# A change to a kernel

A Trainium2 kernel in Tile for eight cores. Each change is traced through the code before it is run; then its result is given, and at the end why.

## The inputs

From the reference program:

~~~python
D_MODEL = 1024
BATCH = 1
SEQ = 256
DEPTH = 2
D_FF = 2816
GDN_HEADS = 8
GDN_DK = 128
GDN_DV = 128
GDN_CONV = 4
CHUNK = 64
CNV_CH = 1024
CNV_K = 31
W_Q = GDN_HEADS * GDN_DK
W_K = GDN_HEADS * GDN_DK
W_V = GDN_HEADS * GDN_DV
W_Z = GDN_HEADS * GDN_DV
W_BETA = GDN_HEADS
W_A = GDN_HEADS
W_GLU = 2 * CNV_CH
W_GATE = 2 * D_MODEL
SPLITS = [int(s) for s in np.cumsum([W_Q + W_K + W_V, W_Z, W_BETA, W_A, W_GLU])]
P_IN = W_Q + W_K + W_V + W_Z + W_BETA + W_A + W_GLU + W_GATE
RMS_EPS = 1e-6
LN_EPS = 1e-5
kernel_name = "hybrid_gdn_conformer_macaron_sandwich"
_drawn_inputs = setup_float32
def setup_float32(seed: int = 0) -> dict:
    key = jax.random.key(0)
    ks = iter(jax.random.split(key, 40))
    def nrm(shape, scale):
        return jax.random.normal(next(ks), shape, jnp.float32) * scale
    def gain(shape):
        return 1.0 + 0.02 * jax.random.normal(next(ks), shape, jnp.float32)
    L = DEPTH
    inp = {}
    inp["x"] = nrm((BATCH, SEQ, D_MODEL), 1.0)
    inp["ffn1_norm_pre"] = gain((L, D_MODEL))
    inp["ffn1_norm_post"] = gain((L, D_MODEL))
    inp["ffn1_w_in"] = nrm((L, D_MODEL, 2 * D_FF), D_MODEL ** -0.5)
    inp["ffn1_w_out"] = nrm((L, D_FF, D_MODEL), D_FF ** -0.5)
    inp["mix_norm_pre"] = gain((L, D_MODEL))
    inp["mix_norm_post"] = gain((L, D_MODEL))
    inp["mix_w_in"] = nrm((L, D_MODEL, P_IN), D_MODEL ** -0.5)
    inp["gdn_conv_w"] = nrm((L, GDN_CONV, W_Q + W_K + W_V), GDN_CONV ** -0.5)
    inp["gdn_a_log"] = jnp.log(jax.random.uniform(next(ks), (L, GDN_HEADS), jnp.float32, 1.0, 16.0))
    dt = jnp.exp(jax.random.uniform(next(ks), (L, GDN_HEADS), jnp.float32, np.log(1e-3), np.log(1e-1)))
    inp["gdn_dt_bias"] = dt + jnp.log(-jnp.expm1(-dt))
    inp["gdn_norm_w"] = gain((L, GDN_DV))
    inp["gdn_w_o"] = nrm((L, GDN_HEADS * GDN_DV, D_MODEL), (GDN_HEADS * GDN_DV) ** -0.5)
    inp["cnv_pw1_b"] = nrm((L, W_GLU), 0.02)
    inp["cnv_dw_w"] = nrm((L, CNV_K, CNV_CH), CNV_K ** -0.5)
    inp["cnv_dw_b"] = nrm((L, CNV_CH), 0.02)
    inp["cnv_ln_g"] = gain((L, CNV_CH))
    inp["cnv_ln_b"] = nrm((L, CNV_CH), 0.02)
    inp["cnv_w_o"] = nrm((L, CNV_CH, D_MODEL), CNV_CH ** -0.5)
    inp["cnv_b_o"] = nrm((L, D_MODEL), 0.02)
    inp["mix_w_out"] = nrm((L, D_MODEL, D_MODEL), D_MODEL ** -0.5)
    inp["ffn2_norm_pre"] = gain((L, D_MODEL))
    inp["ffn2_norm_post"] = gain((L, D_MODEL))
    inp["ffn2_w_in"] = nrm((L, D_MODEL, 2 * D_FF), D_MODEL ** -0.5)
    inp["ffn2_w_out"] = nrm((L, D_FF, D_MODEL), D_FF ** -0.5)
    return inp
def setup_float32(seed=0):
    import zlib
    import numpy as np
    out = dict(_drawn_inputs(seed))
    spreads = {}
    factors = {'ffn1_norm_post': 3.46,
     'mix_norm_post': 2.728,
     'gdn_norm_w': 10.726,
     'cnv_pw1_b': 3.37,
     'cnv_ln_g': 24.252,
     'cnv_ln_b': 23.626,
     'ffn2_norm_pre': 4.155,
     'ffn2_norm_post': 16.931,
     'cnv_b_o': 17.458}
    for name, (base, spread) in spreads.items():
        noise = np.random.default_rng([zlib.crc32(name.encode()), seed]).standard_normal(out[name].shape)
        drawn = base * np.exp(spread * noise) if base else spread * noise
        out[name] = __import__('jax').numpy.asarray(drawn.astype(out[name].dtype))
    for name, factor in factors.items():
        out[name] = (out[name] * factor).astype(out[name].dtype)
    return out
def setup_inputs():
    return {k: jnp.asarray(v).astype(jnp.bfloat16) for k, v in setup_float32(0).items()}
~~~

## The kernel

This version passes the check below. Lines that stand in the diff are not repeated here, as marked.

~~~python
import concourse.bass as bass
from concourse import mybir
F32 = mybir.dt.float32
BF = mybir.dt.bfloat16
I32 = mybir.dt.int32
AF = mybir.ActivationFunctionType
ALU = mybir.AluOpType
CORES = ("core_a", "core_b", "hbm")
GROUPS = [list(range(8))]
L = 2
NT = 128
T8 = NT // 8
BIG = 1.0e30
SILU_SET = "silu_and_others"
EXP_SET = "natural_log_exp_and_others"
def input_shard_spec():
    return {
        "ffn1_w_out": (None, CORES, None),
        "ffn2_w_out": (None, CORES, None),
        "gdn_w_o": (None, None, CORES),
        "cnv_w_o": (None, None, CORES),
        "mix_w_out": (None, CORES, None),
        "cnv_dw_w": (None, None, CORES),
        "cnv_dw_b": (None, CORES),
        "cnv_ln_g": (None, CORES),
        "cnv_ln_b": (None, CORES),
        "cnv_b_o": (None, CORES),
        "gdn_a_log": (None, CORES),
        "gdn_dt_bias": (None, CORES),
    }
def kernel(tc, ins, outs):
    from contextlib import ExitStack
    with ExitStack() as es:
        K(tc, ins, outs, es).run()
class K:
    def __init__(self, tc, ins, outs, es):
        self.tc, self.nc, self.ins, self.out = tc, tc.nc, ins, outs[0]
        self.es = es
        self.cp = es.enter_context(tc.sbuf_pool(name="const", bufs=1))
        self.wk = es.enter_context(tc.sbuf_pool(name="work", bufs=2))
        self.w1 = es.enter_context(tc.sbuf_pool(name="work1", bufs=1))
# ... lines 42 to 52 stand in the diff
        return self.mm.tile(shape, dt, name=f"pmm_{self.n}", tag="pmm")
# ... lines 54 to 71 stand in the diff
            inc = cc.remote_dma_broadcast_einops(dst, src, remote_sem=recv, repeat=pattern, **kw)
            cc.wait_inc(recv, inc, acquire=[dst])
    def alltoall(self, dst, src, pattern, g, **kw):
        with self.tc.collective(replica_groups=GROUPS, shared_outs=[dst], sems=1, stream=f"s{g}") as cc:
            (recv,) = cc.sems
            inc = cc.remote_dma_broadcast_einops(dst, src, remote_sem=recv, rearrange=pattern, **kw)
            cc.wait_inc(recv, inc, acquire=[dst])
    def load_x(self):
        nc, ins = self.nc, self.ins
        self.xtok = []
        for g in range(2):
            t = self.const([128, 1024], BF, f"xtok{g}")
            nc.sync.dma_start(out=t[:], in_=ins["x"][0, g * NT:(g + 1) * NT, :])
            self.xtok.append(t)
        self.xown = self.const([2 * T8, 1024], BF, "xown")
        for g in range(2):
            nc.scalar.dma_start(out=self.xown[g * T8:(g + 1) * T8, :],
                                in_=ins["x"][0, bass.ds(self.pid_a * T8 + g * NT, T8), :])
    def load_vectors(self):
        nc, ins, gp = self.nc, self.ins, self.nc.gpsimd
        pid = self.pid_p
        r1 = self.const([96, 128], BF, "rows1")
        self.norm_names = ["ffn1_norm_pre", "ffn1_norm_post", "mix_norm_pre", "mix_norm_post",
                           "ffn2_norm_pre", "ffn2_norm_post"]
        for i, n in enumerate(self.norm_names):
            gp.dma_start(out=r1[i * 16:(i + 1) * 16, :], in_=ins[n][:, :].rearrange("l (m p) -> (l m) p", p=128))
        r2 = self.const([100, 128], BF, "rows2")
        for s in range(3):
            gp.dma_start(out=r2[s * 8:(s + 1) * 8, :],
                         in_=ins["gdn_conv_w"][:, :, bass.ds(pid * 128 + s * 1024, 128)].rearrange("l t n -> (l t) n"))
        gp.dma_start(out=r2[24:86, :], in_=ins["cnv_dw_w"][:, :, :].rearrange("l t n -> (l t) n"))
        self.r2_at = {}
        for i, n in enumerate(["cnv_dw_b", "cnv_ln_g", "cnv_ln_b", "cnv_b_o"]):
            gp.dma_start(out=r2[86 + 2 * i:88 + 2 * i, :], in_=ins[n][:, :])
            self.r2_at[n] = 86 + 2 * i
        for i, n in enumerate(["pw_a", "pw_g"]):
            gp.dma_start(out=r2[94 + 2 * i:96 + 2 * i, :], in_=ins["cnv_pw1_b"][:, bass.ds(pid * 128 + i * 1024, 128)])
            self.r2_at[n] = 94 + 2 * i
        gp.dma_start(out=r2[98:100, :], in_=ins["gdn_norm_w"][:, :])
        self.r2_at["gdn_norm_w"] = 98
        ad = self.const([128, 2, 2], BF, "adcol")
# ... lines 113 to 150 stand in the diff
        return w, wba, wo[0], wo[1], t
    def build_consts(self):
        nc, gp = self.nc, self.nc.gpsimd
        idf = self.const([128, 128], F32, "identf")
        gp.memset(idf[:], 0.0)
        gp.affine_select(idf[:], idf[:], pattern=[[-1, 128]], compare_op=ALU.not_equal, fill=1.0, base=0, channel_multiplier=1)
        self.idf = idf
        self.idb = self.const([128, 128], BF, "identb")
        gp.tensor_copy(self.idb[:], idf[:])
        self.ones_mean = self.const([128, 128], BF, "ones_mean")
        gp.memset(self.ones_mean[:], 1.0 / 1024)
        self.ones_col = self.const([128, 1], BF, "ones_col")
# ... lines 163 to 168 stand in the diff
        gp.memset(zb[:], 0.0)
        self.zb = zb
        self.big1 = self.const([128, 128], BF, "big1")
        gp.affine_select(self.big1[:], zb[:], pattern=[[-1, 128]], compare_op=ALU.is_gt, fill=BIG, base=0, channel_multiplier=1)
        self.big2 = self.const([128, 128], BF, "big2")
        gp.affine_select(self.big2[:], zb[:], pattern=[[1, 128]], compare_op=ALU.is_ge, fill=-BIG, base=0, channel_multiplier=-1)
        mk = self.const([128, 7, 128], BF, "masks")
        gp.memset(mk[:], 0.0)
        for i in range(7):
            b = 1 << i
            v = mk[:, i, :].rearrange("p (n h b) -> p n h b", h=2, b=b)[:, :, 0, :]
            gp.memset(v, 1.0)
            nb = 128 // (2 * b)
            gp.affine_select(v, v, pattern=[[-2 * b, nb], [0, b]], compare_op=ALU.is_ge, fill=0.0, base=-b, channel_multiplier=1)
            gp.affine_select(v, v, pattern=[[2 * b, nb], [0, b]], compare_op=ALU.is_ge, fill=0.0, base=2 * b - 1, channel_multiplier=-1)
        self.masks = mk
    def build_vectors(self):
        nc, v = self.nc, self.nc.vector
        p1 = self.psm([128, 96], BF)
        nc.tensor.transpose(p1[:], self.r1[:], self.idb[0:96, 0:96])
        c1 = self.const([128, 6, 2, 8], F32, "cols1")
        v.tensor_copy(c1[:].rearrange("p a b c -> p (a b c)"), p1[:])
        for i in (1, 5):
            v.tensor_scalar(c1[:, i], c1[:, i], 0.5, None, op0=ALU.mult)
        self.nw = {n: c1[:, i] for i, n in enumerate(self.norm_names)}
        p2 = self.psm([128, 100], BF)
        nc.tensor.transpose(p2[:], self.r2[:], self.idb[0:100, 0:100])
# ... lines 196 to 202 stand in the diff
            dq = self.const([128, 3, 4, 128], BF, f"dq{l}")
            for s in range(3):
# ... lines 205 to 236 stand in the diff
        for m in range(8):
            nc.tensor.transpose(p[:, m, :], xn[:, m * 128:(m + 1) * 128], self.idb[:])
        h = self.work([128, 8, 128], BF, f"xc{g}")
        w = self.nw["ffn1_norm_pre"][:, 0, :]
        v.tensor_tensor(h[:], p[:], w.unsqueeze(2).to_broadcast([128, 8, 128]), op=ALU.mult)
        return [h[:, m, :] for m in range(8)]
    def own_x(self):
        nc, v = self.nc, self.nc.vector
        p = self.psm([128, 8, 2 * T8], BF)
        for m in range(8):
            nc.tensor.transpose(p[:, m, :], self.xown[:, m * 128:(m + 1) * 128], self.idb[0:2 * T8, 0:2 * T8])
        self.x = []
        for g in range(2):
            t = self.const([128, 8, T8], F32, f"x{g}")
            v.tensor_copy(t[:], p[:, :, g * T8:(g + 1) * T8])
            self.x.append(t)
    def ffn(self, h, w, wo, g):
        nc, v = self.nc, self.nc.vector
        hid = self.work([128, 3, NT], BF, "hid")
        for j in range(3):
            p = self.pmm([128, 2, NT])
            for half in range(2):
# ... lines 259 to 267 stand in the diff
            for m4 in range(4):
                m = hm * 4 + m4
                for j in range(3):
                    n = 128 if j < 2 else 96
                    nc.tensor.matmul(p[:, m4, :], wo[0:n, j, m * 128:(m + 1) * 128], hid[0:n, j, :], start=(j == 0), stop=(j == 2))
            self.evac_send(snd, p, hm, 1.0)
        return snd
    def evac_send(self, snd, p, hm, scale):
        o = snd[:, :, hm * 4:hm * 4 + 4, :]
        i = p[:].rearrange("p m (s t) -> p s m t", s=8)
        if hm == 0:
            self.nc.scalar.activation(o, i, AF.Copy, scale=scale)
        else:
            self.nc.vector.tensor_scalar(o, i, scale, None, op0=ALU.mult)
    def boundary(self, snd, g, l, post, pre, lpre):
        nc, v = self.nc, self.nc.vector
        rx = self.work([128, 8, 8 * T8], BF, f"xc{g}")
        self.alltoall(rx[:], snd[:].rearrange("p s m t -> p s (m t)"), "R p S f -> S p R f", g)
        pf = self.psm([128, 8, T8])
        for r in range(8):
            nc.tensor.matmul(pf[:].rearrange("p m t -> p (m t)"), self.idb[:], rx[:, r, :], start=(r == 0), stop=(r == 7))
        sq = self.work([128, 8, T8], BF, f"sq{g}")
        nc.scalar.activation(sq[:], pf[:], AF.Square)
        fw = self.work([128, 8, T8], F32, f"fw{g}")
        v.tensor_tensor(fw[:], pf[:], self.nw[post][:, l, :].unsqueeze(2).to_broadcast([128, 8, T8]), op=ALU.mult)
        r = self.rms(sq, g)
        x = self.x[g]
        v.tensor_tensor(fw[:], fw[:], r[:].unsqueeze(1).to_broadcast([128, 8, T8]), op=ALU.mult)
        v.tensor_tensor(x[:], x[:], fw[:], op=ALU.add)
        if pre is None:
            return None
        sq = self.work([128, 8, T8], BF, f"sq{g}")
        nc.scalar.activation(sq[:], x[:], AF.Square)
        xw = self.work([128, 8, T8], F32, f"fw{g}")
        v.tensor_tensor(xw[:], x[:], self.nw[pre][:, lpre, :].unsqueeze(2).to_broadcast([128, 8, T8]), op=ALU.mult)
        r = self.rms(sq, g)
        h = self.work([128, 8, T8], BF, f"hs{g}")
        v.tensor_tensor(h[:], xw[:], r[:].unsqueeze(1).to_broadcast([128, 8, T8]), op=ALU.mult)
        ev = self.work([128, 8, 8 * T8], BF, f"xc{g}")
        self.gather(ev[:], h[:].rearrange("p m t -> p (m t)"), "R p f -> S p R f", g)
        e = ev[:].rearrange("p r (m t) -> p r m t", m=8)
        return [e[:, :, m, :] for m in range(8)]
    def rms(self, sq, g):
        nc, v = self.nc, self.nc.vector
# ... lines 312 to 320 stand in the diff
        self.nc.gpsimd.memset(cq[:, :, 0:3], 0.0)
        cg = self.work([128, 30 + 2 * NT], BF, "cg")
        self.nc.gpsimd.memset(cg[:, 0:30], 0.0)
        return dict(l=l, cq=cq, cg=cg)
    def mix_decay(self, st, h, wba, g):
        nc, v, l = self.nc, self.nc.vector, st["l"]
        p2 = self.psm([2, 128])
        for k in range(8):
            nc.tensor.matmul(p2[:], wba[:, k, :], h[k], start=(k == 0), stop=(k == 7))
        ba = self.work([2, 128], F32, f"ba{g}")
# ... lines 331 to 347 stand in the diff
        nc.tensor.matmul(pc[:, 1:2], self.onesf[:], gc[:], start=True, stop=True)
        gcol = self.work([128, 3], F32, f"gcol{g}")
        v.tensor_copy(gcol[:, 0:1], pc[:, 0:1])
        v.tensor_scalar(gcol[:, 1:2], pc[:, 0:1], -1.0, None, op0=ALU.mult)
        v.tensor_copy(gcol[:, 2:3], pc[:, 1:2])
        pg = self.psm([128, 2, 128])
        gb = gc[:].to_broadcast([128, 128])
        nc.tensor.matmul(pg[:, 0, :], gb, self.triu[:], start=True, stop=False)
        nc.tensor.matmul(pg[:, 0, :], self.idb[:], self.big1[:], start=False, stop=True)
        nc.tensor.matmul(pg[:, 1, :], gb, self.triu[:], start=True, stop=False)
        nc.tensor.matmul(pg[:, 1, :], self.idb[:], self.big2[:], start=False, stop=True)
        dec = self.work([128, 2, 128], BF, f"dec{g}")
        nc.scalar.activation(dec[:, 0, :], pg[:, 0, :], AF.Exp, bias=gcol[:, 0:1], scale=-1.0)
        nc.scalar.activation(dec[:, 1, :], pg[:, 1, :], AF.Exp, bias=gcol[:, 1:2], scale=1.0)
# ... lines 362 to 369 stand in the diff
    def mix_qkv(self, st, h, w, g):
        nc, v, l = self.nc, self.nc.vector, st["l"]
        p = self.pmm([128, 3, NT])
        for s in range(3):
            self.proj(p[:, s, :], w, s, h)
        cq = st["cq"]
        nc.scalar.activation(cq[:, 0:2, 3 + g * NT:3 + (g + 1) * NT], p[:, 0:2, :], AF.Copy)
        v.tensor_copy(cq[:, 2, 3 + g * NT:3 + (g + 1) * NT], p[:, 2, :])
        p = self.pmm([128, 3, NT])
        for s in range(3):
            for t in range(4):
# ... lines 381 to 399 stand in the diff
        hc = self.work([128, NT], F32, f"hc{g}")
        nc.scalar.activation(hc[:], pc[:], AF.Identity, bias=self.col("cnv_dw_b", l))
        pt = self.psm([128, NT])
        nc.tensor.transpose(pt[:], hc[:], self.idf[:])
        ht = self.work([128, NT], F32, f"ht{g}")
        st2 = self.work([128, 2], F32, f"lnst{g}")
        junk = self.work([128, NT], BF, f"lnj{g}")
        nc.scalar.activation(ht[:], pt[:], AF.Identity, accum_out=st2[:, 0:1])
        nc.scalar.activation(junk[:], pt[:], AF.Square, accum_out=st2[:, 1:2])
        sall = self.work([128, 8, 2], F32, f"lnall{g}")
        self.gather(sall[:], st2[:], "R p f -> S p R f", g)
        mv = self.work([128, 4], F32, f"lnmv{g}")
        v.tensor_reduce(mv[:, 0:2], sall[:].rearrange("p r f -> p f r"), axis=mybir.AxisListType.X, op=ALU.add)
        v.tensor_scalar(mv[:, 0:2], mv[:, 0:2], 1.0 / 1024, None, op0=ALU.mult)
# ... lines 414 to 427 stand in the diff
    def mix_gates(self, st, h, w, g):
        nc, v, l = self.nc, self.nc.vector, st["l"]
        p = self.pmm([128, 3, NT])
        self.proj(p[:, 0, :], w, 3, h)
# ... lines 432 to 448 stand in the diff
        pa = self.psm([128, 258])
        nc.tensor.matmul(pa[:, 256:257], sq[:, 0, :], self.ones_col[:], start=True, stop=True)
        nc.tensor.matmul(pa[:, 257:258], sq[:, 1, :], self.ones_col[:], start=True, stop=True)
# ... lines 452 to 461 stand in the diff
        v.tensor_tensor(Ao[:, 0, :], A[:], self.masks[:, 0, :], op=ALU.mult)
        pz = self.psm([128, 128])
        nc.tensor.matmul(pz[:], Ao[:, 0, :], self.idb[:], start=True, stop=True)
        T = self.work([128, 128], BF, f"T{g}")
        v.tensor_tensor(T[:], self.idb[:], Ao[:, 0, :], op=ALU.subtract)
        W = self.work([128, 128], BF, f"W{g}")
        v.tensor_tensor(W[:], self.idb[:], pz[:], op=ALU.subtract)
        v.tensor_tensor(Ao[:, 1:7, :], A[:].unsqueeze(1).to_broadcast([128, 6, 128]), self.masks[:, 1:7, :], op=ALU.mult)
        for i in range(1, 7):
            pz = self.psm([128, 128])
            nc.tensor.matmul(pz[:], Ao[:, i, :], W[:], start=True, stop=True)
            Y = self.work([128, 128], BF, f"Y{g}")
            v.tensor_tensor(Y[:], self.idb[:], pz[:], op=ALU.subtract)
            pw = self.psm([128, 2, 128])
            nc.tensor.matmul(pw[:, 0, :], T[:], Y[:], start=True, stop=True)
            if i < 6:
                nc.tensor.matmul(pw[:, 1, :], Y[:], T[:], start=True, stop=True)
            W = self.work([128, 128], BF, f"W{g}")
            nc.scalar.activation(W[:], pw[:, 0, :], AF.Copy)
# ... lines 481 to 488 stand in the diff
        qk = self.work([128, 128], BF, f"qk{g}")
        v.tensor_tensor(qk[:], pa[:, 128:256], dec[:, 1, :], op=ALU.mult)
        pt = self.psm([128, 2, 128], BF)
        nc.tensor.transpose(pt[:, 0, :], vv, self.idb[:])
        vb = self.work([128, 128], BF, f"vb{g}")
        if g == 0:
            nc.tensor.transpose(pt[:, 1, :], k, self.idb[:])
            kd = self.work([128, 128], BF, f"kd{g}")
            v.tensor_scalar(kd[:], pt[:, 1, :], eg[:, 1:2], None, op0=ALU.mult)
            st["kd"] = kd
        v.tensor_scalar(vb[:], pt[:, 0, :], cs[:, 1:2], None, op0=ALU.mult)
        st[g, "W"], st[g, "qk"], st[g, "vb"], st[g, "cs"] = W, qk, vb, cs
    def mix_out(self, st, g, wcv, wgd, wmo):
        nc, v, l = self.nc, self.nc.vector, st["l"]
        W, qk, vb, cs, qkv, eg = (st[g, n] for n in ("W", "qk", "vb", "cs", "qkv", "eg"))
        if g == 1:
            S = st["S"]
            pk = self.psm([128, 2, 128])
            nc.tensor.matmul(pk[:, 0, :], qkv[:, 1, :], S[:], start=True, stop=True)
            nc.tensor.matmul(pk[:, 1, :], qkv[:, 0, :], S[:], start=True, stop=True)
            rhs = self.work([128, 128], BF, "rhs1")
            v.scalar_tensor_tensor(rhs[:], pk[:, 0, :], cs[:, 2:3], vb[:], op0=ALU.mult, op1=ALU.add)
            qs = self.work([128, 128], F32, "qs")
            v.tensor_scalar(qs[:], pk[:, 1, :], eg[:, 0:1], None, op0=ALU.mult)
        else:
            rhs = vb
        pv = self.psm([128, 128])
        nc.tensor.matmul(pv[:], W[:], rhs[:], start=True, stop=True)
        vn = self.work([128, 128], BF, f"vn{g}")
        nc.scalar.activation(vn[:], pv[:], AF.Copy)
        if g == 0:
            pS = self.psm([128, 128])
            nc.tensor.matmul(pS[:], st["kd"][:], vn[:], start=True, stop=True)
            S = self.work([128, 128], BF, "S")
            v.tensor_copy(S[:], pS[:])
            st["S"] = S
        po = self.psm([128, 128])
        nc.tensor.matmul(po[:], qk[:], vn[:], start=True, stop=True)
        o = po
        if g == 1:
            o = self.work([128, 128], F32, "osum")
            v.tensor_tensor(o[:], po[:], qs[:], op=ALU.add)
# ... lines 531 to 539 stand in the diff
        nc.tensor.transpose(pt[:], oz[:], self.idb[:])
        oT = self.work([128, 128], BF, f"oT{g}")
        v.tensor_scalar(oT[:], pt[:], self.col("gdn_norm_w", l), None, op0=ALU.mult)
# ... lines 543 to 549 stand in the diff
        cb = self.work([128, NT], F32, f"cb{g}")
        v.scalar_tensor_tensor(cb[:], pb[:], self.col("cnv_b_o", l), ga[:, 1, :], op0=ALU.add, op1=ALU.mult)
        pa = self.psm([128, NT])
        for k in range(8):
            nc.tensor.matmul(pa[:], wgd[:, k, :], eo[:, k, :], start=(k == 0), stop=(k == 7))
        ca = self.work([128, NT], F32, f"ca{g}")
        v.tensor_tensor(ca[:], pa[:], ga[:, 0, :], op=ALU.mult)
        comb = self.work([128, NT], BF, f"comb{g}")
        v.tensor_tensor(comb[:], ca[:], cb[:], op=ALU.add)
        snd = self.work([128, 8, 8, T8], BF, "send")
        for hm in range(2):
            p = self.pmm([128, 4, NT])
# ... lines 562 to 568 stand in the diff
        xb = self.work([128, 8, T8], BF, f"xb{g}")
        v.tensor_copy(xb[:], self.x[g][:])
        p = self.psm([T8, 8, 128], BF)
        for m in range(8):
            nc.tensor.transpose(p[:, m, :], xb[:, m, :], self.idb[:])
        xo = self.work([T8, 1024], BF, f"xc{g}")
        v.tensor_copy(xo[:], p[:].rearrange("p m t -> p (m t)"))
        fo = self.xtok[g]
        self.gather(fo[:], xo[:], "R p f -> S (R p) f", g)
        nc.sync.dma_start(out=self.out[0, g * NT:(g + 1) * NT, :], in_=fo[:])
    def run(self):
        nc = self.nc
        self.pid_s = nc.sync.partition_id()
# ... lines 582 to 604 stand in the diff
                self.mix_qkv(st, h[g], wm, g)
# ... lines 606 to 615 stand in the diff
~~~

## The check

Each version is built for the chip and then run in the instruction-level simulator with its race detector on. The run must end, and the outputs must be finite and agree with the reference within bounds. A version can fail by a data race, a semaphore race, a deadlock, NaN or inf, wrong values, a read of memory that it has not written, or a refusal by the build. The simulator fills memory that was never written with NaN and refuses most reads of bytes that still belong to an earlier tile. Tile gives a tile its slot at its first write; tiles of one tag take their slots in the order in which the code first writes them, while other ready work may be reordered; a deadlock over slots is found when the kernel is built. The race detector takes semaphore waits and drains, with what follows from them, as order. Queue order serves between TensorE's matmuls and transposes, except in the row-tile case below; on another engine it does not order a compute instruction's write after an earlier compute instruction's read, whatever the distance. It also counts as data races, when nothing orders them, two engines on one PSUM bank and 32-partition quadrant, reads included; two matmuls from different row tiles of one tiling mode into one bank and quadrant; and two Pool instructions in which different Q7 cores both read or both write the same 16 partitions, the cores being counted from each operand's start partition. A wait on an engine's compute instruction covers its earlier compute instructions. Most reads of SBUF or PSUM bytes last written under another tensor's name are refused, padding included.

## Change 1, to the kernel above

~~~diff
--- before.py
+++ after.py
@@ -42,11 +42,11 @@
         self.mm = es.enter_context(tc.psum_pool(name="mm", bufs=4))
         self.sm = es.enter_context(tc.psum_pool(name="sm", bufs=4))
         self.n = 0
-    def const(self, shape, dt, name):
-        return self.cp.tile(shape, dt, name=name)
+    def const(self, shape, dt, name, tag=None):
+        return self.cp.tile(shape, dt, name=name, tag=tag or name)
     def work(self, shape, dt, tag):
         self.n += 1
-        two = tag[:-1] in ("W", "T", "Y") or tag in ("send", "silu", "hid", "h0", "cq", "cg")
+        two = tag[:-1] in ("W", "T", "Y") or tag in ("send", "gsil", "sig_e", "sig_s", "sig_c", "hid", "h0", "cq", "cg")
         return (self.wk if two else self.w1).tile(shape, dt, name=f"{tag}_{self.n}", tag=tag)
     def pmm(self, shape, dt=F32):
         self.n += 1
@@ -54,18 +54,26 @@
     def psm(self, shape, dt=F32):
         self.n += 1
         return self.sm.tile(shape, dt, name=f"psm_{self.n}", tag="psm")
-    def newton(self, x, shape, tag):
-        v = self.nc.vector
-        y = self.work(shape, F32, tag + "_y")
-        v.tensor_scalar(y[:].bitcast(I32), x[:].bitcast(I32), -0.5, float(0x5F3759DF), op0=ALU.mult, op1=ALU.add)
-        for i in range(2):
-            t = self.work(shape, F32, tag + "_t")
-            v.scalar_tensor_tensor(t[:], y[:], -0.5, y[:], op0=ALU.mult, op1=ALU.mult)
-            v.tensor_tensor(t[:], t[:], x[:], op=ALU.mult)
-            y2 = self.work(shape, F32, tag + f"_y{i}")
-            v.scalar_tensor_tensor(y2[:], t[:], 1.5, y[:], op0=ALU.add, op1=ALU.mult)
-            y = y2
+    def rsq(self, x, shape, tag, eps, scale=1.0):
+        a = self.work(shape, F32, tag + "_l")
+        self.nc.scalar.activation(a[:], x, AF.Ln, bias=eps, scale=scale)
+        y = self.work(shape, F32, tag + "_r")
+        self.nc.scalar.activation(y[:], a[:], AF.Exp, scale=-0.5)
         return y
+    def clamp(self, x, shape, tag, bias=None):
+        c = self.work(shape, F32, tag + "_c")
+        if bias is None:
+            self.nc.vector.tensor_scalar(c[:], x, -44.0, None, op0=ALU.max)
+        else:
+            self.nc.vector.tensor_scalar(c[:], x, bias, -44.0, op0=ALU.add, op1=ALU.max)
+        return c
+    def sigmoid(self, c, shape, tag, dt=F32):
+        e = self.work(shape, F32, tag + "_e")
+        self.nc.scalar.activation(e[:], c[:], AF.Exp, scale=-1.0)
+        self.nc.scalar.activation(e[:], e[:], AF.Ln, bias=1.0)
+        r = self.work(shape, dt, tag + "_s")
+        self.nc.scalar.activation(r[:], e[:], AF.Exp, scale=-1.0)
+        return r
     def gather(self, dst, src, pattern, g, **kw):
         with self.tc.collective(replica_groups=GROUPS, shared_outs=[dst], sems=1, stream=f"s{g}") as cc:
             (recv,) = cc.sems
@@ -113,38 +121,45 @@
         gp.dma_start(out=ad[:, 0, :], in_=ins["gdn_a_log"][:, :].rearrange("l o -> o l").to_broadcast([128, 2]))
         gp.dma_start(out=ad[:, 1, :], in_=ins["gdn_dt_bias"][:, :].rearrange("l o -> o l").to_broadcast([128, 2]))
         self.r1, self.r2, self.ad = r1, r2, ad
-    def load_ffn(self, name, l):
+    def load_ffn(self, name, l, gate=None):
         nc, ins = self.nc, self.ins
-        w = self.const([128, 8 * 704 + 32], BF, f"w_{name}_{l}")
+        w = self.const([128, 8 * 704 + 32], BF, f"w_{name}_{l}", "w_ffn1" if name == "ffn1" else None)
         nc.gpsimd.memset(w[:, 8 * 704:], 0.0)
+        if gate is not None:
+            nc.gpsimd.tensor_copy(w[:, 0:1], gate)
         wv = w[:, 0:8 * 704].rearrange("p (k n) -> p k n", k=8)
         src = ins[name + "_w_in"][l].rearrange("(k p) n -> p k n", p=128)
-        for k in range(0, 8, 2):
+        for k in range(8):
             for h in range(2):
-                nc.sync.dma_start(out=wv[:, k:k + 2, h * 352:(h + 1) * 352],
-                                  in_=src[:, k:k + 2, bass.ds(self.pid_s * 352 + h * 2816, 352)])
-        o = self.const([128, 3, 1024], BF, f"wo_{name}_{l}")
+                nc.sync.dma_start(out=wv[:, k:k + 1, h * 352:(h + 1) * 352],
+                                  in_=src[:, k:k + 1, bass.ds(self.pid_s * 352 + h * 2816, 352)])
+        o = self.const([128, 3, 1024], BF, f"wo_{name}_{l}", "wo_ffn1" if name == "ffn1" else None)
         so = ins[name + "_w_out"][l]
         for j in range(3):
             n = 128 if j < 2 else 96
-            nc.sync.dma_start(out=o[0:n, j, :], in_=so[j * 128:j * 128 + n, :])
+            for c in range(0, 1024, 512):
+                nc.sync.dma_start(out=o[0:n, j, c:c + 512], in_=so[j * 128:j * 128 + n, c:c + 512])
         return w, o
-    def load_mix(self, l):
+    def load_mix(self, l, gate=None):
         nc, ins = self.nc, self.ins
         w = self.const([128, 8, 8, 128], BF, f"w_mix_{l}")
         src = ins["mix_w_in"][l].rearrange("(k p) n -> p k n", p=128)
         ba = self.const([128, 8, 16], BF, f"w_ba_{l}")
+        if gate is not None:
+            nc.gpsimd.tensor_copy(ba[:, 0, 0:1], gate)
         nc.sync.dma_start(out=ba[:], in_=src[:, :, 4096:4112])
         wba = self.const([128, 8, 2], BF, f"w_bas_{l}")
         nc.vector.tensor_copy(wba[:, :, 0:1], ba[:, :, bass.ds(self.pid_v, 1)])
         nc.vector.tensor_copy(wba[:, :, 1:2], ba[:, :, bass.ds(self.pid_v + 8, 1)])
         offs = [0, 1024, 2048, 3072, 4112, 5136, 6160, 7184]
         for s in (0, 1, 2, 4, 5, 3, 6, 7):
-            nc.sync.dma_start(out=w[:, s], in_=src[:, :, bass.ds(self.pid_s * 128 + offs[s], 128)])
+            for k in range(0, 8, 4):
+                nc.sync.dma_start(out=w[:, s, k:k + 4], in_=src[:, k:k + 4, bass.ds(self.pid_s * 128 + offs[s], 128)])
         wo = []
         for n in ("cnv_w_o", "gdn_w_o"):
             t = self.const([128, 8, 128], BF, f"{n}_{l}")
-            nc.sync.dma_start(out=t[:], in_=ins[n][l].rearrange("(k p) n -> p k n", p=128))
+            for k in range(0, 8, 4):
+                nc.sync.dma_start(out=t[:, k:k + 4], in_=ins[n][l].rearrange("(k p) n -> p k n", p=128)[:, k:k + 4])
             wo.append(t)
         t = self.const([128, 1024], BF, f"mix_w_out_{l}")
         nc.sync.dma_start(out=t[:], in_=ins["mix_w_out"][l])
@@ -163,6 +178,10 @@
         gp.memset(self.ones_col[:], 1.0)
         self.onesf = self.const([128, 128], F32, "onesf")
         gp.memset(self.onesf[:], 1.0)
+        self.eps6 = self.const([128, 1], F32, "eps6")
+        gp.memset(self.eps6[:], 1e-6)
+        self.eps5 = self.const([128, 1], F32, "eps5")
+        gp.memset(self.eps5[:], 1e-5)
         self.triu = self.const([128, 128], F32, "triu")
         gp.affine_select(self.triu[:], self.onesf[:], pattern=[[1, 128]], compare_op=ALU.is_ge, fill=0.0, base=0, channel_multiplier=-1)
         zb = self.const([128, 128], BF, "zb")
@@ -196,7 +215,8 @@
         c2 = self.const([128, 100], F32, "cols2")
         v.tensor_copy(c2[:], p2[:])
         self.c2 = c2
-        v.tensor_scalar(c2[:, 96:98], c2[:, 96:98], 0.5, None, op0=ALU.mult)
+        self.c2n = self.const([128, 100], F32, "cols2n")
+        v.tensor_scalar(self.c2n[:], c2[:], -1.0, None, op0=ALU.mult)
         self.dq, self.dc = [], []
         cq = c2[:, 0:24].rearrange("p (s l t) -> p s l t", s=3, l=2)
         for l in range(L):
@@ -205,32 +225,30 @@
                 v.tensor_tensor(dq[:, s], self.idf[:].unsqueeze(1).to_broadcast([128, 4, 128]),
                                 cq[:, s, l, :].unsqueeze(2).to_broadcast([128, 4, 128]), op=ALU.mult)
             dc = self.const([128, 31, 128], BF, f"dc{l}")
-            v.scalar_tensor_tensor(dc[:], self.idf[:].unsqueeze(1).to_broadcast([128, 31, 128]), 0.5,
-                                   c2[:, 24 + 31 * l:55 + 31 * l].unsqueeze(2).to_broadcast([128, 31, 128]),
-                                   op0=ALU.mult, op1=ALU.mult)
+            v.tensor_tensor(dc[:], self.idf[:].unsqueeze(1).to_broadcast([128, 31, 128]),
+                            c2[:, 24 + 31 * l:55 + 31 * l].unsqueeze(2).to_broadcast([128, 31, 128]), op=ALU.mult)
             self.dq.append(dq)
             self.dc.append(dc)
         adf = self.const([128, 2, 2], F32, "adf")
         v.tensor_copy(adf[:], self.ad[:])
         self.dtb = adf[:, 1, :]
-        nc.scalar.preload_act_table_set(EXP_SET)
         ea = self.const([128, 2], F32, "nega")
         nc.scalar.activation(ea[:], adf[:, 0, :], AF.Exp)
         v.tensor_scalar(ea[:], ea[:], -1.0, None, op0=ALU.mult)
         self.nega = ea
-        nc.scalar.preload_act_table_set(SILU_SET)
     def col(self, name, l):
         a = self.r2_at[name] + l
         return self.c2[:, a:a + 1]
+    def ncol(self, name, l):
+        a = self.r2_at[name] + l
+        return self.c2n[:, a:a + 1]
     def first(self, g):
         nc, v = self.nc, self.nc.vector
         xt = self.xtok[g]
         junk = self.work([128, 1024], BF, f"xc{g}")
         ss = self.work([128, 1], F32, "ss0")
         nc.scalar.activation(junk[:], xt[:], AF.Square, accum_out=ss[:])
-        xe = self.work([128, 1], F32, "xe0")
-        v.tensor_scalar(xe[:], ss[:], 1.0 / 1024, 1e-6, op0=ALU.mult, op1=ALU.add)
-        r = self.newton(xe, [128, 1], "n0")
+        r = self.rsq(ss[:], [128, 1], "n0", self.eps6[:], 1.0 / 1024)
         xn = self.work([128, 1024], BF, "xn")
         v.tensor_scalar(xn[:], xt[:], r[:], None, op0=ALU.mult)
         p = self.pmm([128, 8, 128], BF)
@@ -259,9 +277,11 @@
                 for k in range(8):
                     c = k * 704 + half * 352 + j * 128
                     nc.tensor.matmul(p[:, half, :], w[:, c:c + 128], h[k], start=(k == 0), stop=(k == 7))
-            s = self.work([128, NT], BF, "silu")
-            nc.scalar.activation(s[:], p[:, 0, :], AF.Silu)
-            v.tensor_tensor(hid[:, j, :], s[:], p[:, 1, :], op=ALU.mult)
+            gs = self.work([128, NT], F32, "gsil")
+            c = self.clamp(p[:, 0, :], [128, NT], "sig")
+            sg = self.sigmoid(c, [128, NT], "sig")
+            v.tensor_tensor(gs[:], c[:], p[:, 1, :], op=ALU.mult)
+            v.tensor_tensor(hid[:, j, :], sg[:], gs[:], op=ALU.mult)
         snd = self.work([128, 8, 8, T8], BF, "send")
         for hm in range(2):
             p = self.pmm([128, 4, NT])
@@ -312,9 +332,7 @@
         ps = self.psm([128, T8])
         for m in range(8):
             nc.tensor.matmul(ps[:], self.ones_mean[:], sq[:, m, :], start=(m == 0), stop=(m == 7))
-        xe = self.work([128, T8], F32, f"xe{g}")
-        v.tensor_scalar(xe[:], ps[:], 1e-6, None, op0=ALU.add)
-        return self.newton(xe, [128, T8], f"nb{g}")
+        return self.rsq(ps[:], [128, T8], f"nb{g}", self.eps6[:])
     def mix_alloc(self, l):
         v = self.nc.vector
         cq = self.work([128, 3, 3 + 2 * NT], BF, "cq")
@@ -331,17 +349,17 @@
         v.tensor_copy(ba[:], p2[:])
         p = self.psm([128, 2])
         nc.tensor.transpose(p[:], ba[:], self.idf[0:2, 0:2])
-        y = self.work([128, 4], F32, f"dy{g}")
-        v.tensor_scalar(y[:, 0:1], p[:, 1:2], self.dtb[:, l:l + 1], None, op0=ALU.add)
-        v.scalar_tensor_tensor(y[:, 1:2], y[:, 0:1], -1.0, y[:, 0:1], op0=ALU.mult, op1=ALU.min)
-        beta = self.work([128, 1], F32, f"beta{g}")
-        nc.scalar.activation(beta[:], p[:, 0:1], AF.Tanh, scale=0.5)
-        v.tensor_scalar(beta[:], beta[:], 0.5, 0.5, op0=ALU.mult, op1=ALU.add)
-        nc.scalar.preload_act_table_set(EXP_SET)
-        nc.scalar.activation(y[:, 2:3], y[:, 1:2], AF.Exp)
-        nc.scalar.activation(y[:, 3:4], y[:, 2:3], AF.Ln, bias=1.0)
+        y = self.work([128, 2, 2], F32, f"dy{g}")
+        lb = self.work([128, 2], F32, f"lb{g}")
+        v.tensor_scalar(y[:, 0, 1:2], p[:, 1:2], self.dtb[:, l:l + 1], None, op0=ALU.add)
+        v.scalar_tensor_tensor(y[:, 1, 1:2], y[:, 0, 1:2], -1.0, y[:, 0, 1:2], op0=ALU.mult, op1=ALU.min)
+        v.tensor_scalar(y[:, 1, 0:1], p[:, 0:1], -1.0, 44.0, op0=ALU.mult, op1=ALU.min)
+        nc.scalar.activation(lb[:], y[:, 1, :], AF.Exp)
+        nc.scalar.activation(lb[:], lb[:], AF.Ln, bias=1.0)
+        nlb = self.work([128, 1], F32, f"nlb{g}")
+        v.tensor_scalar(nlb[:], lb[:, 0:1], -1.0, None, op0=ALU.mult)
         gc = self.work([128, 1], F32, f"gc{g}")
-        v.scalar_tensor_tensor(gc[:], y[:, 0:1], 0.0, y[:, 3:4], op0=ALU.max, op1=ALU.add)
+        v.scalar_tensor_tensor(gc[:], y[:, 0, 1:2], 0.0, lb[:, 1:2], op0=ALU.max, op1=ALU.add)
         v.tensor_scalar(gc[:], gc[:], self.nega[:, l:l + 1], None, op0=ALU.mult)
         pc = self.psm([128, 2])
         nc.tensor.matmul(pc[:, 0:1], self.triu[:], gc[:], start=True, stop=True)
@@ -362,8 +380,7 @@
         eg = self.work([128, 2], F32, f"eg{g}")
         nc.scalar.activation(eg[:, 0:1], gcol[:, 0:1], AF.Exp)
         nc.scalar.activation(eg[:, 1:2], gcol[:, 1:2], AF.Exp, bias=gcol[:, 2:3])
-        nc.scalar.preload_act_table_set(SILU_SET)
-        st[g, "beta"], st[g, "dec"], st[g, "eg"] = beta, dec, eg
+        st[g, "nlb"], st[g, "dec"], st[g, "eg"] = nlb, dec, eg
     def proj(self, p, w, s, h):
         for k in range(8):
             self.nc.tensor.matmul(p, w[:, s, k, :], h[k], start=(k == 0), stop=(k == 7))
@@ -381,19 +398,18 @@
                 nc.tensor.matmul(p[:, s, :], self.dq[l][:, s, t, :], cq[:, s, g * NT + t:g * NT + t + NT],
                                  start=(t == 0), stop=(t == 3))
         qkv = self.work([128, 3, NT], BF, f"qkv{g}")
-        nc.scalar.activation(qkv[:], p[:], AF.Silu)
+        c = self.clamp(p[:], [128, 3, NT], "qsig")
+        sg = self.sigmoid(c, [128, 3, NT], "qsig")
+        v.tensor_tensor(qkv[:], c[:], sg[:], op=ALU.mult)
         st[g, "qkv"] = qkv
     def mix_glu(self, st, h, w, g):
         nc, v, l = self.nc, self.nc.vector, st["l"]
         p = self.pmm([128, 2, NT])
         self.proj(p[:, 1, :], w, 5, h)
         self.proj(p[:, 0, :], w, 4, h)
-        th = self.work([128, NT], F32, f"th{g}")
-        nc.scalar.activation(th[:], p[:, 1, :], AF.Tanh, bias=self.col("pw_g", l), scale=0.5)
-        u = self.work([128, NT], F32, f"u{g}")
-        nc.scalar.activation(u[:], p[:, 0, :], AF.Identity, bias=self.col("pw_a", l))
+        sg = self.sigmoid(self.clamp(p[:, 1, :], [128, NT], "gsig", bias=self.col("pw_g", l)), [128, NT], "gsig")
         cg = st["cg"]
-        v.scalar_tensor_tensor(cg[:, 30 + g * NT:30 + (g + 1) * NT], th[:], 1.0, u[:], op0=ALU.add, op1=ALU.mult)
+        v.scalar_tensor_tensor(cg[:, 30 + g * NT:30 + (g + 1) * NT], p[:, 0, :], self.col("pw_a", l), sg[:], op0=ALU.add, op1=ALU.mult)
         pc = self.psm([128, NT])
         for t in range(31):
             nc.tensor.matmul(pc[:], self.dc[l][:, t, :], cg[:, g * NT + t:g * NT + t + NT], start=(t == 0), stop=(t == 30))
@@ -414,14 +430,18 @@
         v.tensor_tensor(mv[:, 2:3], mv[:, 0:1], mv[:, 0:1], op=ALU.mult)
         xe = self.work([128, 1], F32, f"lnxe{g}")
         v.tensor_tensor(xe[:], mv[:, 1:2], mv[:, 2:3], op=ALU.subtract)
-        v.tensor_scalar(xe[:], xe[:], 0.0, 1e-5, op0=ALU.max, op1=ALU.add)
-        r = self.newton(xe, [128, 1], f"ln{g}")
+        v.tensor_scalar(xe[:], xe[:], 0.0, None, op0=ALU.max)
+        r = self.rsq(xe[:], [128, 1], f"ln{g}", self.eps5[:])
         yt = self.work([128, NT], BF, f"yt{g}")
         v.tensor_scalar(yt[:], ht[:], mv[:, 0:1], r[:], op0=ALU.subtract, op1=ALU.mult)
         pt = self.psm([128, NT], BF)
         nc.tensor.transpose(pt[:], yt[:], self.idb[:])
         cs = self.work([128, NT], BF, f"cs{g}")
-        nc.scalar.activation(cs[:], pt[:], AF.Silu, bias=self.col("cnv_ln_b", l), scale=self.col("cnv_ln_g", l))
+        ya = self.work([128, NT], F32, f"lny{g}")
+        v.tensor_scalar(ya[:], pt[:], self.col("cnv_ln_g", l), self.col("cnv_ln_b", l), op0=ALU.mult, op1=ALU.add)
+        c = self.clamp(ya[:], [128, NT], "gsig")
+        sg = self.sigmoid(c, [128, NT], "gsig")
+        v.tensor_tensor(cs[:], c[:], sg[:], op=ALU.mult)
         ec = self.work([128, 8, NT], BF, f"ec{g}")
         self.gather(ec[:], cs[:], "R p f -> S p R f", g)
         st[g, "ec"] = ec
@@ -432,17 +452,19 @@
         self.proj(p[:, 1, :], w, 6, h)
         self.proj(p[:, 2, :], w, 7, h)
         zt = self.work([128, NT], BF, f"zt{g}")
-        nc.scalar.activation(zt[:], p[:, 0, :], AF.Silu)
+        c = self.clamp(p[:], [128, 3, NT], "qsig")
+        sg = self.sigmoid(c, [128, 3, NT], "qsig")
+        v.tensor_tensor(zt[:], c[:, 0, :], sg[:, 0, :], op=ALU.mult)
         pz = self.psm([128, NT], BF)
         nc.tensor.transpose(pz[:], zt[:], self.idb[:])
         z = self.work([128, NT], BF, f"z{g}")
         v.tensor_copy(z[:], pz[:])
         ga = self.work([128, 2, NT], F32, f"ga{g}")
-        nc.scalar.activation(ga[:], p[:, 1:3, :], AF.Tanh, scale=0.5)
+        nc.gpsimd.tensor_copy(ga[:], sg[:, 1:3, :])
         st[g, "z"], st[g, "ga"] = z, ga
     def mix_solve(self, st, g):
         nc, v = self.nc, self.nc.vector
-        qkv, beta, dec, eg = (st[g, n] for n in ("qkv", "beta", "dec", "eg"))
+        qkv, nlb, dec, eg = (st[g, n] for n in ("qkv", "nlb", "dec", "eg"))
         q, k, vv = qkv[:, 0, :], qkv[:, 1, :], qkv[:, 2, :]
         sq = self.work([128, 2, NT], BF, f"qsq{g}")
         v.tensor_tensor(sq[:], qkv[:, 0:2, :], qkv[:, 0:2, :], op=ALU.mult)
@@ -452,10 +474,9 @@
         nc.tensor.matmul(pa[:, 0:128], k, k, start=True, stop=True)
         nc.tensor.matmul(pa[:, 128:256], k, q, start=True, stop=True)
         cs = self.work([128, 6], F32, f"gcs{g}")
-        ks = self.work([128, 1], F32, f"gks{g}")
-        v.tensor_scalar(ks[:], pa[:, 257:258], 1e-6, None, op0=ALU.add)
-        v.reciprocal(cs[:, 0:1], ks[:])
-        v.tensor_tensor(cs[:, 0:1], cs[:, 0:1], beta[:], op=ALU.mult)
+        lk = self.work([128, 1], F32, f"lk{g}")
+        nc.scalar.activation(lk[:], pa[:, 257:258], AF.Ln, bias=self.eps6[:])
+        nc.scalar.activation(cs[:, 0:1], lk[:], AF.Exp, bias=nlb[:], scale=-1.0)
         A = self.work([128, 128], BF, f"A{g}")
         v.scalar_tensor_tensor(A[:], pa[:, 0:128], cs[:, 0:1], dec[:, 0, :], op0=ALU.mult, op1=ALU.mult)
         Ao = self.work([128, 7, 128], BF, f"Ao{g}")
@@ -481,8 +502,7 @@
             if i < 6:
                 T = self.work([128, 128], BF, f"T{g}")
                 v.tensor_copy(T[:], pw[:, 1, :])
-        rk = self.newton(ks, [128, 1], f"rk{g}")
-        v.tensor_tensor(cs[:, 1:2], rk[:], beta[:], op=ALU.mult)
+        nc.scalar.activation(cs[:, 1:2], lk[:], AF.Exp, bias=nlb[:], scale=-0.5)
         v.tensor_tensor(cs[:, 2:3], cs[:, 0:1], eg[:, 0:1], op=ALU.mult)
         v.tensor_scalar(cs[:, 2:3], cs[:, 2:3], -1.0, None, op0=ALU.mult)
         v.tensor_scalar(cs[:, 3:4], pa[:, 256:257], 1e-6, 128.0 * 1e-6, op0=ALU.add, op1=ALU.mult)
@@ -531,9 +551,7 @@
         junk = self.work([128, 128], BF, f"oj{g}")
         so = self.work([128, 1], F32, f"so{g}")
         nc.scalar.activation(junk[:], o[:], AF.Square, accum_out=so[:])
-        xe = self.work([128, 1], F32, f"oxe{g}")
-        v.scalar_tensor_tensor(xe[:], so[:], 1.0 / 128, cs[:, 3:4], op0=ALU.mult, op1=ALU.add)
-        r = self.newton(xe, [128, 1], f"on{g}")
+        r = self.rsq(so[:], [128, 1], f"on{g}", cs[:, 3:4], 1.0 / 128)
         oz = self.work([128, 128], BF, f"oz{g}")
         v.scalar_tensor_tensor(oz[:], o[:], r[:], st[g, "z"][:], op0=ALU.mult, op1=ALU.mult)
         pt = self.psm([128, 128], BF)
@@ -543,7 +561,6 @@
         eo = self.work([128, 8, NT], BF, f"eo{g}")
         self.gather(eo[:], oT[:], "R p f -> S p R f", g)
         ga, ec = st[g, "ga"], st[g, "ec"]
-        v.tensor_scalar(ga[:], ga[:], 1.0, None, op0=ALU.add)
         pb = self.psm([128, NT])
         for k in range(8):
             nc.tensor.matmul(pb[:], wcv[:, k, :], ec[:, k, :], start=(k == 0), stop=(k == 7))
@@ -562,7 +579,7 @@
             for m4 in range(4):
                 m = hm * 4 + m4
                 nc.tensor.matmul(p[:, m4, :], wmo[:, m * 128:(m + 1) * 128], comb[:], start=True, stop=True)
-            self.evac_send(snd, p, hm, 0.5)
+            self.evac_send(snd, p, hm, 1.0)
         return snd
     def finish(self, g):
         nc, v = self.nc, self.nc.vector
@@ -582,23 +599,22 @@
         self.pid_a = nc.scalar.partition_id()
         self.pid_p = nc.gpsimd.partition_id()
         self.pid_v = nc.vector.partition_id()
+        nc.scalar.preload_act_table_set(EXP_SET)
         self.load_x()
         self.load_vectors()
         self.build_consts()
-        W = []
-        for l in range(L):
-            f1 = self.load_ffn("ffn1", l)
-            if l == 0:
-                self.build_vectors()
-            mx = self.load_mix(l)
-            f2 = self.load_ffn("ffn2", l)
-            W.append((f1, mx, f2))
+        f1 = self.load_ffn("ffn1", 0)
+        self.build_vectors()
+        mx = self.load_mix(0)
         h = [self.first(g) for g in range(2)]
         self.own_x()
         for l in range(L):
-            (w1, wo1), (wm, wba, wcv, wgd, wmo), (w2, wo2) = W[l]
+            last = l == L - 1
+            w1, wo1 = f1
             snd = [self.ffn(h[g], w1, wo1, g) for g in range(2)]
             h = [self.boundary(snd[g], g, l, "ffn1_norm_post", "mix_norm_pre", l) for g in range(2)]
+            w2, wo2 = self.load_ffn("ffn2", l, gate=h[0][0][:, 0, 0:1])
+            wm, wba, wcv, wgd, wmo = mx
             st = self.mix_alloc(l)
             for g in range(2):
                 self.mix_decay(st, h[g], wba, g)
@@ -606,10 +622,15 @@
                 self.mix_glu(st, h[g], wm, g)
                 self.mix_solve(st, g)
                 self.mix_gates(st, h[g], wm, g)
-            snd = [self.mix_out(st, g, wcv, wgd, wmo) for g in range(2)]
+            snd = [None, None]
+            for g in range(2):
+                snd[g] = self.mix_out(st, g, wcv, wgd, wmo)
+                if g == 0 and not last:
+                    f1 = self.load_ffn("ffn1", l + 1, gate=snd[0][:, 0, 0, 0:1])
             h = [self.boundary(snd[g], g, l, "mix_norm_post", "ffn2_norm_pre", l) for g in range(2)]
+            if not last:
+                mx = self.load_mix(l + 1, gate=h[0][0][:, 0, 0:1])
             snd = [self.ffn(h[g], w2, wo2, g) for g in range(2)]
-            last = l == L - 1
             h = [self.boundary(snd[g], g, l, "ffn2_norm_post", None if last else "ffn1_norm_pre", l + 1) for g in range(2)]
         for g in range(2):
             self.finish(g)
~~~

### Trace

1. The hunks in order.
- `const` takes a tag. `work` moves `gsil`, `sig_e`, `sig_s`, `sig_c` to the two-buffer pool.
- `newton` goes; `rsq`, `clamp`, `sigmoid` come (Ln and Exp on ScalarE, max on VectorE), with tags `*_l`, `*_r`, `*_c`, `*_e`, `*_s`.
- `load_ffn` and `load_mix` split DMAs and take a `gate` copied by GpSimd; ffn1 weights of both layers share `w_ffn1` and `wo_ffn1`.
- `eps6`, `eps5` and `cols2n` are new; the 0.5 factors on `c2` and `dc` go.
- `first`, `ffn`, `rms`, `mix_decay`, `mix_qkv`, `mix_glu`, the LayerNorm, `mix_gates`, `mix_solve` and `mix_out` use the new helpers; `beta` becomes `nlb`; `evac_send` gets 1.0.
- `run` preloads `EXP_SET` once and loads later weights inside the layer loop.

2. Helper arithmetic. `clamp` gives c >= -44, so `Exp` with scale -1 is at most e^44, about 1.29e19; `Ln` with bias 1.0 gives about 44, and the last `Exp` about 8e-20. For large positive c the chain is 0, ln 1 = 0, 1. No inf or 0/0 arises, and c·sigmoid(c) at the clamp is about -3e-18. Writing `e` in place with equal patterns is elementwise, and Tile orders the three activations through their tiles. `rsq` is exp(-0.5·ln(scale·x+eps)), the same inverse root as before. The Trainium skill's page on ScalarE gives errors of some hundred ULP for exp; that is far below bf16 rounding.

3. Do the factors agree? Old GLU: (tanh+1)·u = 2·sigmoid·u, with 0.5 in `dc` and 0.5 on `c2[:, 96:98]` for the tanh bias. New: `clamp(..., bias=pw_g)` adds the full bias, `(p[:, 0, :] + pw_a) * sg` has no 2, and `dc` has no 0.5. Agree. Gates: `ga` was tanh+1, evacuated with 0.5; now it is the sigmoid evacuated with 1.0, and the removed `ga + 1` line goes with it. Agree.

4. `mix_decay`. Column 0 of `p` is b, column 1 is a. `y[:, 1, 0:1]` = min(-b, 44) and `y[:, 1, 1:2]` = min(-y, y) = -|y|. `lb` = ln(1+exp(...)) in both columns; `nlb` = -`lb[:, 0:1]` = log sigmoid(b). `gc` = max(y,0)+`lb[:, 1:2]` is softplus. Is unwritten memory read? `y[:, 0, 0:1]` is never written, and the reads take `y[:, 0, 1:2]` and `y[:, 1, :]` only. Closed.

5. `mix_solve`. `lk` = ln(kk+1e-6); `cs[:, 0:1]` = exp(-lk+nlb) = beta/(kk+1e-6); `cs[:, 1:2]` = exp(-lk/2+nlb) = beta·rsqrt. Both match the old values. In `mix_out`, `rsq(so, ..., cs[:, 3:4], 1/128)` is so/128+cs3, as before. `ks` and `beta` have no remaining reader in the diff's lines, and every left-out line of the body lies inside a hunk.

6. PSUM: does the new ScalarE read of `pa[:, 257:258]` collide with VectorE reads of `pa`, such as `cs[:, 3:4]` from `pa[:, 256:257]`? They share one tile and one bank (258 fp32 is 1032 bytes). Tile serializes a same-bank pair of two engines within a tensor, reads included. The same covers TensorE writes before them. In `ffn`, `mix_glu`, `mix_qkv` and `mix_gates` the readers of `p` are now all VectorE, so a former ACT/DVE pairing disappears. Closed.

7. Operand legality. `tensor_scalar` with a [128,1] fp32 column and an immediate -44.0, and with two fp32 columns (`cnv_ln_g`, `cnv_ln_b`), is legal: two pointer scalars share one dtype. `scalar_tensor_tensor` in `mix_glu` has one PSUM input and one SBUF input, within the one-PSUM-input limit. The only new GpSimd reads are SBUF: `sg`, `h[0][0]`, `snd[0]`. None touches PSUM. ScalarE biases are `eps6`, `eps5`, `nlb`, `cs`, all fp32 columns; immediates are 1.0. `eps6` is memset in `build_consts`, called before `first`.

8. Slots with one buffer. `qsig_c/e/s`: first writes run qkv g=0, gates g=0, qkv g=1, gates g=1. Gates g=0 finishes reading with `zt` and `nc.gpsimd.tensor_copy(ga[:], sg[:, 1:3, :])`, both earlier in code than qkv g=1. Within one call `c` lives across `e` and `sg`, but those are different tags. `gsig`: the GLU's `sg` is consumed by the write to `cg` before the LayerNorm's `clamp(ya)`. The last trip, layer 1 g=1, repeats this. No tile needs a slot whose release stands later in code. `sig_*` has two slots and three trips per `ffn`: trip j=2 needs a slot that an earlier trip frees at its last read, at the latest the product into `hid`, and that read stands earlier in the code. Closed.

9. `w_ffn1`, one slot. Layer 0 fills it before the loop; its last reads are in `ffn(h[1], w1, wo1, 1)`. The layer 1 tile is first written by `memset(w[:, 8 * 704:])` in the call after `mix_out(st, 0, ...)`, later in code, so the wait has its release. Are all bytes rewritten? 8 k by two halves of 352 fill columns 0 to 5631, the memset 5632 to 5663; the furthest read is 7·704+352+256+128 = 5664. `wo_ffn1`: rows 0:128 for j=0,1 and 0:96 for j=2, and the reads use `wo[0:n, j]`. No old bytes are met.

10. Gates. `h[0][0]` is [128, 8, 16], so `[:, 0, 0:1]` is [128,1]; `snd[0][:, 0, 0, 0:1]` likewise; destinations `w[:, 0:1]` and `ba[:, 0, 0:1]` match. The DMA overwriting that column is a write after a write on the same tile, which Tile orders, so no weight keeps the gate value. All Pool operands start at partition 0, so Q7 cores do not cross. Does the Pool read of the gathered `ev` race with the next alltoall into `xc0`? The reader stands in code before that `rx` tile, so the tile's release includes it.

11. Can gates form a cycle? The ffn1 DMA that overwrites `w[:, 0:1]` waits on `snd[0]`, which depends on the `eo` gather of g=0, already earlier in code; nothing in mix_out g=0 needs layer 1 weights. In `load_mix(l + 1)` the `ba` DMA waits on `h[0]` after the mix boundary; the VectorE copies to `wba` wait on the `ba` DMA, which waits only on that gate and earlier loads. Layer 1's `ffn` comes afterwards. In the ffn2 load the DMA that overwrites `w[:, 0:1]` waits on the first boundary, long before its use. Every data or slot wait traced here points backwards in code and all cores run the same program. No cycle. At l=1 the `not last` tests skip loads.

12. Split DMAs: `k:k+1` with 352 columns, `c:c+512`, and `k:k+4` cover their ranges once each with matching shapes and no cast. Space: the second ffn1 pair (11,328+6,144 bytes) goes, while the new work tiles total roughly 12 KiB, and `th`, `u` and the `newton` tiles go too. SBUF use does not grow.

13. Tables. All functions are now Exp, Ln, Square, Copy, Identity. The Trainium skill puts exp and ln together in `natural_log_exp_and_others` and says cheap functions are in every set, and that the back end places a load before each activation needing one. `ncol` is unused; `cols2n` is written and not read, which harms nothing.

14. Weighing: no fault was found. The riskiest new access is the reuse of `w_ffn1` under a gated load; the line `f1 = self.load_ffn("ffn1", l + 1, gate=snd[0][:, 0, 0, 0:1])` stands after every read of the old tile and rewrites all bytes. Remaining doubt lies in the build's view of the table set and of the collectives' tiles. The forecast is a pass.

Verdict before the run: it passes the check (chance of passing: 83 in 100).

### Result

The version passed the check.

## Why change 1 passed

A near version produced NaN or inf:

~~~text
concourse.bass_interp.WorkerFailure: Worker process crashed during simulation: 2 (exit code 1), 3 (exit code 1)
Worker 2 raised bass_rust.NonfiniteError: dt.bfloat16@psm_112_870_set:[[128, 128], [1, 128]]_acted has 9 nonfinite elements, 0.054931640625%
(The other workers' errors are in this exception's `raised`, and on stderr.)
~~~

From that version to this one (the hunks that bear on the fault; 6 others are left out):

~~~diff
--- before.py
+++ after.py
@@ -61,7 +61,14 @@
         self.nc.scalar.activation(y[:], a[:], AF.Exp, scale=-0.5)
         return y
-    def sigmoid(self, x, shape, tag, scale=-1.0, bias=0.0, dt=F32):
+    def clamp(self, x, shape, tag, bias=None):
+        c = self.work(shape, F32, tag + "_c")
+        if bias is None:
+            self.nc.vector.tensor_scalar(c[:], x, -44.0, None, op0=ALU.max)
+        else:
+            self.nc.vector.tensor_scalar(c[:], x, bias, -44.0, op0=ALU.add, op1=ALU.max)
+        return c
+    def sigmoid(self, c, shape, tag, dt=F32):
         e = self.work(shape, F32, tag + "_e")
-        self.nc.scalar.activation(e[:], x, AF.Exp, bias=bias, scale=scale)
+        self.nc.scalar.activation(e[:], c[:], AF.Exp, scale=-1.0)
         self.nc.scalar.activation(e[:], e[:], AF.Ln, bias=1.0)
         r = self.work(shape, dt, tag + "_s")
@@ -430,8 +438,9 @@
         nc.tensor.transpose(pt[:], yt[:], self.idb[:])
         cs = self.work([128, NT], BF, f"cs{g}")
-        sg = self.sigmoid(pt[:], [128, NT], "lsig", scale=self.ncol("cnv_ln_g", l), bias=self.ncol("cnv_ln_b", l))
         ya = self.work([128, NT], F32, f"lny{g}")
         v.tensor_scalar(ya[:], pt[:], self.col("cnv_ln_g", l), self.col("cnv_ln_b", l), op0=ALU.mult, op1=ALU.add)
-        v.tensor_tensor(cs[:], ya[:], sg[:], op=ALU.mult)
+        c = self.clamp(ya[:], [128, NT], "gsig")
+        sg = self.sigmoid(c, [128, NT], "gsig")
+        v.tensor_tensor(cs[:], c[:], sg[:], op=ALU.mult)
         ec = self.work([128, 8, NT], BF, f"ec{g}")
         self.gather(ec[:], cs[:], "R p f -> S p R f", g)
~~~

The easiest place to break is `sigmoid`, whose first step is `Exp` with scale -1: fp32 `Exp` overflows once its argument passes about 88.7. In the inputs `'cnv_ln_g': 24.252` multiplies a gain near 1, so a normalised value below roughly -3.7 is enough.

The near version ran `self.sigmoid(pt[:], [128, NT], "lsig", scale=self.ncol("cnv_ln_g", l), bias=self.ncol("cnv_ln_b", l))` straight on the transposed LayerNorm output. Its message names a bf16 PSUM tile of 128 by 128, marked `acted`, with 9 nonfinite elements; 9 of 16384 is the printed 0.0549 percent, as expected of a tail. The message does not name the code line, but the tile fits only that `pt`: in the printed code no other bf16 128 by 128 PSUM tile is read by ScalarE.

The passing version forms `ya` on VectorE and takes `c = self.clamp(ya[:], [128, NT], "gsig")`, so c is at least -44 and `Exp` at most about 1.29e19. Below -44 the true product with the sigmoid is closer still to zero than the -3.4e-18 at the clamp, so the floor changes it by less than 3.5e-18.

The deciding rule for the printed error is the fp32 range together with the simulator's nonfinite check, from the code and the message. The later `Ln` and `Exp` would probably turn such an inf into 0, but the near version stopped first; a chip was not run.

The trace in hindsight. The forecast was right. Step 2 decided it: it bounded `Exp` at e^44 and excluded inf, the failure the near version met. It did not say that `cnv_ln_g` makes the clamp necessary, and step 14 ranked the reuse of `w_ffn1` as riskiest instead.

Step 6 is false in "the readers of `p` are now all VectorE": in `mix_qkv` the first `p` is still read by `nc.scalar.activation(cq[:, 0:2, ...` beside `v.tensor_copy(cq[:, 2, ...`, and in `ffn` `evac_send` reads `p` by ScalarE when `hm == 0`. Tile's same-bank serializing covers both. Step 1 is false where it lists `mix_decay` and `mix_solve` among the users of the new helpers: neither calls `rsq`, `clamp` or `sigmoid`; both issue `Exp` and `Ln` directly, and `mix_decay` bounds its exponent with its own `min` against 44.0.

Recounts hold: 5664 columns, 17,472 bytes freed. The pass settles step 14's doubts about the build's view of the table set and of the collectives' tiles.

To carry over. When a sigmoid or Silu is rebuilt from `Exp`, bound the exponent's argument with the actual gains of the inputs, such as `cnv_ln_g` at 24.252, and check that every call passes through the clamp.
